# A change to a kernel

A Trainium2 kernel in raw Bass. Each change is traced through the code before it is run; then its result is given, and at the end why.

## The inputs

From the reference program:

~~~python
D_MODEL = 1024
BATCH = 1
SEQ = 256
DEPTH = 1
PLE_DIM = 256
D_POOL = 512
POOL_WINDOWS = (2, 4, 8, 16)
N_POOL_GROUPS = len(POOL_WINDOWS)
POOL_GROUP = D_POOL // N_POOL_GROUPS
D_ATTN = D_MODEL - D_POOL
N_HEADS = 8
HEAD_DIM = D_ATTN // N_HEADS
MOBA_BLOCK = 256
MOBA_TOPK = 3
Q_CHUNK = 32
NUM_BUCKETS = 32
MAX_DISTANCE = 128
D_FF = 2816
CONV_WIDTH = 3
EPS = 1e-6
D_IN = D_POOL + 3 * D_ATTN
DEPTH_2 = 2
CONV_WIDTH_2 = 512
CONV_K = 3
SWA_HEADS = 8
SWA_KV_HEADS = 2
SWA_HEAD_DIM = 64
WINDOW = 128
SWA_BLOCK = 128
GLA_HEADS = 4
GLA_DK = 64
GLA_DV = 128
GLA_GATE_RANK = 16
GLA_GATE_TAU = 16.0
GLA_CHUNK = 64
MLA_HEADS = 4
MLA_Q_RANK = 256
MLA_KV_RANK = 128
MLA_NOPE = 64
MLA_ROPE = 32
MLA_V = 128
MLA_BLOCK = 128
ROPE_THETA = 10000.0
D_FF_2 = ((-(-8 * D_MODEL // 3) + 255) // 256) * 256
ALPHA = (2.0 * DEPTH_2) ** 0.25
BETA = (8.0 * DEPTH_2) ** -0.25
LN_EPS = 1e-5
RMS_EPS = 1e-6
N_EVEN = (DEPTH_2 + 1) // 2
N_ODD = DEPTH_2 // 2
EVEN_IN = sum(EVEN_SPLITS)
def setup_inputs(seed=0):
    out = dict(first_inputs(seed))
    for name, value in second_inputs(seed + 1).items():
        if name != "x":
            out[name + "_2"] = value
    return out
def setup_inputs(seed=0):
    import zlib
    import numpy as np
    out = dict(_drawn_inputs(seed))
    spreads = {}
    factors = {'conv_b': 3.52,
     'ev_sinks_2': 8.0,
     'od_gla_w_gate_2': 3.902,
     'od_gla_b_gate_2': 8.0,
     'od_gla_norm_g_2': 8.0,
     'od_mla_q_norm_g_2': 8.0,
     'od_mla_kv_norm_g_2': 8.0}
    for name, (base, spread) in spreads.items():
        noise = np.random.default_rng([zlib.crc32(name.encode()), seed]).standard_normal(out[name].shape)
        drawn = base * np.exp(spread * noise) if base else spread * noise
        out[name] = __import__('jax').numpy.asarray(drawn.astype(out[name].dtype))
    for name, factor in factors.items():
        out[name] = (out[name] * factor).astype(out[name].dtype)
    return out
~~~

## The kernel

This version passes the check below. Parts that the changes do not touch are left out, as marked.

~~~python
from contextlib import ExitStack
import math
import numpy as np
import concourse.bass as bass
from concourse import mybir
F32 = mybir.dt.float32
F32R = mybir.dt.float32r
U8 = mybir.dt.uint8
ALU = mybir.AluOpType
ACT = mybir.ActivationFunctionType
AX_X = mybir.AxisListType.X
P = 128
# ... lines 13 to 78 left out
def build(nc, d, out):
    with ExitStack() as ctx:
# ... lines 81 to 132 left out
        ps = ctx.enter_context(nc.psum_tensor("ps", [P, 8, 512], F32))
# ... lines 134 to 165 left out
        names = """vec_loaded consts_loaded late_loaded last_consts_loaded pool_const table_ready table_copied table_stored bias_loaded
# ... lines 167 to 169 left out
            row_sq_ready row_var_ready last_loaded row_root_ready rows_dve rows_act rows_turned
# ... lines 171 to 176 left out
        S = {n: sem(n) for n in names}
# ... lines 178 to 182 left out
        def bank(b, a=0, n=512):
            return ps[:, b, a:a + n]
        def chunk(b, c):
            return ps[:, b, c * SEQ:c * SEQ + SEQ]
# ... lines 187 to 337 left out
        def _(pe):
# ... lines 339 to 355 left out
                    if i == 0 and half == 0:
                        pe.wait_ge(S["head_hi"], 1)
                    else:
                        pe.wait_ge(S["split_hi_done"], i + 1)
                    for k in range(2):
                        pe.wait_ge(S["norm_hi"], 2 * i + k + 1)
                        for c in (2 * half, 2 * half + 1):
                            product(w_hi, op_hi, c, k, start=i == 0 and k == 0 and c % 2 == 0)
                for half in range(2):
                    if i == 0 and half == 0:
                        pe.wait_ge(S["head_lo"], 1)
                    else:
                        pe.wait_ge(S["split_done"], i + 1)
                    for k in range(2):
                        for c in (2 * half, 2 * half + 1):
                            product(w_lo, op_hi, c, k)
                pe.wait_ge(S["operand_ready"], i + 1)
                for k in range(2):
                    for c in range(4):
                        m = product(w_hi, op_lo, c, k)
                given(m)
            def first_chunks(o, p, operand, hi=op_hi, lo=op_lo):
                outs = ((o, unit.n % SLOTS), (p, (unit.n + 1) % SLOTS))
                pe.wait_ge(S["split_done"], unit.at(2))
                for k in range(NCH):
                    pe.wait_ge(S["norm_hi"], 8 * operand + k + 1)
                    w = slice(k * P, k * P + P)
                    for dst, s in outs:
                        pe.matmul(dst, w_hi[:, s, w], hi[:, k, :], start=k == 0, stop=False)
                        pe.matmul(dst, w_lo[:, s, w], hi[:, k, :], start=False, stop=False)
                for k in range(NCH):
                    if k % 2 == 0:
                        pe.wait_ge(S["operand_ready"], 4 * operand + k // 2 + 1)
                    w = slice(k * P, k * P + P)
                    m = [pe.matmul(dst, w_hi[:, s, w], lo[:, k, :], start=False, stop=k == NCH - 1)
                         for dst, s in outs]
                for last in m:
                    given(last)
            def out_chunk(o, hi=op_hi, lo=op_lo, half=None, ks=range(NCH)):
                if not ks:
                    return
                s = take()
                for k in ks if half is None else range(4 * half, 4 * half + 4):
                    w = slice(k * P, k * P + P)
                    m = three(o, w_hi[:, s, w], w_lo[:, s, w], hi[:, k, :], lo[:, k, :], k == 0, k == NCH - 1)
                if k == NCH - 1:
                    given(m)
            def row_chunk(xh, xl, first, last, half=None):
                s = take()
                for t in range(2) if half is None else (half,):
                    a, b = xh[:, t * P:t * P + P], xl[:, t * P:t * P + P]
                    for f in range(2):
                        n = slice(f * 512, f * 512 + 512)
                        pe.matmul(bank(2 * t + f), a, w_hi[:, s, n], start=first, stop=False, skip_group_check=True)
                        pe.matmul(bank(2 * t + f), a, w_lo[:, s, n], start=False, stop=False, skip_group_check=True)
                        m = pe.matmul(bank(2 * t + f), b, w_hi[:, s, n], start=False, stop=last,
                                      skip_group_check=True)
                        if last and t + f < 2:
                            m.then_inc(S["acc_done"], 1)
                if half != 0:
                    given(m)
            def ple_part(o, c, k):
                s, w = take(), slice((2 * c + k) * P, (2 * c + k) * P + P)
                return three(o, w_hi[:, s, w], w_lo[:, s, w], p_hi[:, k, :], p_lo[:, k, :], k == 0, k == 1)
            def ple_with_turned_rows():
                pe.wait_ge(S["p_split"], 1)
                for c in range(2):
                    for k in range(2):
                        m = ple_part(chunk(7, c), c, k)
                m.then_inc(S["ple_done"], 1)
                for t in range(2):
                    if t:
                        ple_part(chunk(0, 0), 2, 0)
                        ple_part(chunk(0, 0), 2, 1)
                    for f in range(2):
                        pe.wait_ge(*((S["rows_dve"], t + 1) if t == f else (S["rows_act"], t + 1)))
                        for c in range(4 * f, 4 * f + 4):
                            m = pe.transpose(turned_apart(c)[:, t * P:t * P + P], y_tok[:, t, c * P:c * P + P], ident[:])
                            if t and c % 2:
                                m.then_inc(S["rows_turned"], 1)
# ... lines 436 to 449 stand in the diff
                                m.then_inc(S["rows_turned"], 1)
            def row_part(ahead, xh, xl, t, last=False):
                pe.wait_ge(S["split_done"], unit.at(ahead + 1))
                s, tok = (unit.n + ahead) % SLOTS, slice(t * P, t * P + P)
                for f in range(2):
                    n = slice(f * 512, f * 512 + 512)
                    pe.matmul(bank(2 * t + f), xh[:, tok], w_hi[:, s, n], start=False, stop=False, skip_group_check=True)
                    pe.matmul(bank(2 * t + f), xh[:, tok], w_lo[:, s, n], start=False, stop=False, skip_group_check=True)
                    m = pe.matmul(bank(2 * t + f), xl[:, tok], w_hi[:, s, n], start=False, stop=last, skip_group_check=True)
                    if last and t + f < 2:
                        m.then_inc(S["acc_done"], 1)
                if last and t:
                    m.then_inc(S["units_done"], 2)
                    unit.n += 2
            def in_chunk(xh, xl, first, last, by_bank=True, half=None, base=0):
                s = take()
                for c in range(NCH) if half is None else range(4 * half, 4 * half + 4):
                    w = slice(c * P, c * P + P)
                    m = three(chunk(base + c // 2, c % 2), w_hi[:, s, w], w_lo[:, s, w], xh, xl, first and c % 2 == 0, last,
                              skip_group_check=True)
                    if last and by_bank and c in (1, 3, 5):
                        m.then_inc(S["acc_done"], 1)
                if half != 0:
                    given(m)
            def token_unit(n, xh, xl, k0, kn, last, banks=(4, 5), between=None):
                s = take()
                for k in range(kn):
                    if k and between:
                        between()
                    w = slice(k * n, k * n + n)
                    for t in range(2):
                        tok = slice(t * P, t * P + P)
                        o = bank(banks[t], 0, n)
                        a, b = xh[:, k0 + k, tok], xl[:, k0 + k, tok]
                        pe.matmul(o, a, w_hi[:, s, w], start=k0 + k == 0, stop=False)
                        pe.matmul(o, a, w_lo[:, s, w], start=False, stop=False)
                        m = pe.matmul(o, b, w_hi[:, s, w], start=False, stop=last and k == kn - 1)
                given(m)
            def mean_of_x(o):
                x_means[0] += 1
                x_sums[0] += 1
                pe.wait_ge(S["x_summed"], x_sums[0])
                pe.wait_ge(S["mean_rounded"], 1)
                pe.matmul(o, mean_r[:], sum_hi, start=True, stop=False)
                pe.matmul(o, mean_r[:], sum_lo, start=False, stop=True).then_inc(S["x_mean"], 1)
            x_means, x_sums = [0], [0]
            def mean_from_row(o):
                x_means[0] += 1
                pe.matmul(o, w_gate[:, 256:384], proj[0:33, 2, :], start=True, stop=True).then_inc(S["x_mean"], 1)
            def token_means(b, cols):
                parts = [(col, w, src) for col, w, chunks in cols for src in chunks]
                for i, (col, w, src) in enumerate(parts):
                    src = src() if callable(src) else src
                    for t in range(2):
                        m = pe.matmul(ps[:, b, col + t:col + t + 1], src[:, t * P:t * P + P], mean_w[:, w, 0:1],
                                      start=i + t == 0, stop=i + 1 == len(parts), skip_group_check=True)
                m.then_inc(S["stat_done"], 1)
            def square_mean(b, chunks=2):
                def src(c):
                    if c == 0 or c == 4:
                        sums[0] += 2 if chunks == 2 else 1
                        pe.wait_ge(S["sq_summed"], sums[0])
                    return sq[:, c, :]
                token_means(b, [(0, 0, [lambda c=c: src(c) for c in (0, 1, 4)[:chunks]])])
            sums = [0]
            def spread(places):
                spreads[0] += 1
                pe.wait_ge(S["tok_rinv_ready"], spreads[0])
                for i, (col, b, at) in enumerate(places):
                    m = pe.transpose(bank(b, at, P), tok_rinv[:, col:col + 1].to_broadcast([P, P]), ident[:])
                m.then_inc(S["spread_done"], 1)
            spreads = [0]
            def add_residual():
                for c in range(NCH):
                    if c % 2 == 0:
                        pe.wait_ge(S["x_centred"], 12 + c // 2 + 1)
                    for t in range(2):
                        pe.matmul(ps[:, 2 * t + c // 4, c % 4 * P:c % 4 * P + P], x[:, c, t * P:t * P + P], ident[:],
                                  start=False, stop=False, is_transpose=True, skip_group_check=True)
            norms = [0]
            def feed_forward(operand, free, scaled, shifted=True, final=False):
                hi, lo, n = (op_hi_wide, op_lo_wide, SEQ + 2) if shifted else (op_hi, op_lo, SEQ)
                def up(c):
                    out_chunk(bank(4 + 2 * c, 0, n), hi, lo)
# ... lines 534 to 623 left out
                pe.wait_ge(S["mix_ready"], mixed)
                for e in range(2):
                    for j in range(3):
                        m = pe.transpose(bank(6 + e, j * P, P), pair_logit[:, g % 2, e, j * P:j * P + P], ident[:])
                m.then_inc(S["pair_turned"], 1)
            def pair_values(g, v):
                pe.wait_ge(S["pair_copied"], g + 1)
                rows, t = (slice(0, 64), slice(64, 128)), pair_probT[:, g % 2]
                for e in range(2):
                    pe.matmul(ps[rows[e], 6, 384:512], v(e, 0), t[:, e, 0:P], start=True, stop=True, skip_group_check=True)
                for e in range(2):
                    pe.matmul(ps[rows[e], 7, 384:512], v(e, 0), t[:, e, P:SEQ], start=True, stop=False, skip_group_check=True)
                for e in range(2):
                    m = pe.matmul(ps[rows[e], 7, 384:512], v(e, 1), t[:, e, SEQ:384], start=False, stop=True,
                                  skip_group_check=True)
                m.then_inc(S["pair_summed"], 1)
            def row_filler(c, mixed, half=None):
                pe.wait_ge(S["mix_ready"], mixed)
                row_chunk(mix_hi[:, c, :], mix_lo[:, c, :], c == 0, c == 7, half=half)
            def mix_filler(c, mixed, half=None):
                pe.wait_ge(S["mix_ready"], mixed)
                in_chunk(mix_hi[:, c, :], mix_lo[:, c, :], c == 0, c == 7, half=half)
            pe.wait_ge(S["pool_const"], 3)
            for _ in range(5):
                pe.matmul(bank(4, 0, 3 * P), mean_w[:, 0, :], mean_w[:].rearrange("p a b -> p (a b)"),
                          start=True, stop=True)
            for i in range(4):
                head_unit(i)
            pe.wait_ge(S["pool_const"], 4)
            square_mean(6)
            pe.wait_ge(S["consts_loaded"], 16 * len(consts))
            pe.matmul(ps[0:HEADS, 7, 0:384], rel[:], strip, start=True, stop=True).then_inc(S["table_ready"], 1)
            for c in range(4, 12):
                if c >= 8:
                    pe.wait_ge(S["evac"], EV_IN + c - 3)
                if c == 4:
                    out_chunk(in_out(c), half=0)
                    spread([(0, 6, SEQ), (1, 6, SEQ + P)])
                    out_chunk(in_out(c), half=1)
                else:
                    out_chunk(in_out(c))
            def moba_scores(p):
                pair_scores(p, lambda e: proj[e * 64:e * 64 + 64, 4 + p, :], lambda e: proj[e * 64:e * 64 + 64, 8 + p, :])
            def moba_values(p):
                pair_values(p, lambda e, t: vtok[:, t, p * P + e * 64:p * P + e * 64 + 64])
            for i in range(4):
                if i == 3:
                    pe.wait_ge(S["evac"], EV_IN + 12)
                    moba_scores(0)
                token_unit(512, op_hi, op_lo, 2 * i, 2, i == 3, banks=(6, 7))
                if i == 1:
                    pe.wait_ge(S["late_loaded"], 16 * len(late_consts))
                    pe.wait_ge(S["pooled"], 1)
                    for g in range(4):
                        m = pe.matmul(chunk(g // 2, g % 2), wpool[:, g, :], proj[:, g, :], start=True, stop=True)
                    m.then_inc(S["pool_mixed"], 1)
            moba_scores(1)
            row_filler(0, 4)
            pe.wait_ge(S["evac"], EV_IN + 14)
            pair_turn(0, 4)
            moba_scores(2)
            row_filler(1, 4)
            moba_values(0)
            row_filler(2, 4)
            pair_turn(1, 5)
            moba_scores(3)
            row_filler(3, 4)
            moba_values(1)
            row_filler(4, 5, 0)
            pair_turn(2, 6)
            row_filler(4, 5, 1)
            moba_values(2)
            row_filler(5, 6)
            pair_turn(3, 7)
            row_filler(6, 7, 0)
            moba_values(3)
            row_filler(6, 7, 1)
            row_filler(7, 8)
            ple_with_turned_rows()
            feed_forward(1, ("x_chunk", 8), 1, shifted=False)
# ... lines 704 to 711 stand in the diff
                    pe.wait_ge(S["sig_done"], c - 3)
                if c == 0:
                    first_chunks(chunk(gate_bank(0), 0), chunk(gate_bank(1), 0), 2, mix_hi, mix_lo)
                    pe.wait_ge(S["x_chunk"], 16)
                elif c > 1:
                    out_chunk(chunk(gate_bank(c), 0), mix_hi, mix_lo)
            for c in range(18):
                if c >= 4:
                    pe.wait_ge(S["evac"], EV_EVEN + c - 3)
                if c == 2:
                    pe.wait_ge(S["sig_done"], 8)
                if c == 0:
                    pe.wait_ge(S["sig_done"], 6)
                    first_chunks(chunk(0, 0), chunk(1, 0), 3)
                elif c > 1:
                    out_chunk(chunk(c % 4, 0))
                if c == 8:
                    mean_of_x(chunk(6, 0))
            def swa_scores(p):
                pair_scores(4 + p, lambda e: proj[e * 64:e * 64 + 64, 12 + p, :], lambda e: swa_k[e * 64:e * 64 + 64, :])
            def swa_values(p):
                pair_values(4 + p, lambda e, t: vtok[:, t, e * 64:e * 64 + 64])
            pe.wait_ge(S["evac"], EV_EVEN + 17)
            swa_scores(0)
            pe.wait_ge(S["evac"], EV_EVEN + 18)
            mix_filler(0, 12)
            pe.wait_ge(S["x_mean_copied"], 1)
            for t in range(2):
                m = pe.transpose(bank(6, t * P, P), swa_v[:, t * P:t * P + P], ident[:])
            m.then_inc(S["v_turned"], 1)
            swa_scores(1)
            mix_filler(1, 12)
            pe.wait_ge(S["evac"], EV_EVEN + 19)
            pair_turn(4, 12)
            swa_scores(2)
            mix_filler(2, 12)
            swa_values(0)
            mix_filler(3, 12, 0)
            pair_turn(5, 13)
            swa_scores(3)
            mix_filler(3, 12, 1)
            swa_values(1)
            mix_filler(4, 13)
            pair_turn(6, 14)
            mix_filler(5, 14, 0)
            swa_values(2)
            mix_filler(5, 14, 1)
            pair_turn(7, 15)
            mix_filler(6, 15, 0)
            swa_values(3)
            mix_filler(6, 15, 1)
            mix_filler(7, 16)
            feed_forward(4, ("z_ready", 4), 2)
            first, second = slice(0, 64), slice(64, 128)
            def span_pair(i):
                if i == 0:
                    pe.wait_ge(S["spans_rounded"], 1)
                    pe.wait_ge(S["gate_split"], 1)
                else:
                    pe.wait_ge(S["fade"], 2 * i)
                for a in range(2):
                    for t in range(2):
                        at = 2 * i + (2 * t if i == 3 else 0)
                        both = spans[:, at:at + 2, :].rearrange("p l k -> p (l k)")
                        own = slice(t * SEQ + a * P, t * SEQ + a * P + P)
                        pe.matmul(chunk(6 + a, t), log_hi[:, own], both, start=True, stop=False)
                        m = pe.matmul(chunk(6 + a, t), log_lo[:, own], both, start=False, stop=True)
                m.then_inc(S["span_done"], 1)
            def diagonal():
                pe.wait_ge(S["evac"], EV_ODD + 5)
                for b in range(4):
                    for h, r in enumerate((first, second)):
                        m = pe.matmul(bank(4 + h, b * P, P), key_query[r, b * P:b * P + P],
                                      key_query[r, 512 + b * P:512 + b * P + P], start=True, stop=True)
                m.then_inc(S["level_done"], 1)
            def level(i):
                pe.wait_ge(S["faded"], i)
                pe.wait_ge(S["level_kept"], i)
                kq, m = faded[i % 2], LEVELS[i]
                for b in range(4):
# ... lines 792 to 837 left out
            token_unit(512, mix_hi, mix_lo, 0, 2, False, banks=(2, 3), between=latent_means)
# ... lines 839 to 929 left out
        def _(act):
            own = Chain(act, S["act_step"])
            unit, split, head_count, hidden = (Cursor() for _ in range(4))
            def split_hi(between=None):
# ... lines 934 to 937 left out
                if centred(split.n):
# ... lines 939 to 941 left out
                    if between:
                        between()
# ... lines 944 to 954 left out
            def step(ahead=True, between=None):
                if ahead:
                    split_hi(between)
                unit.n += 1
# ... lines 959 to 1029 left out
            def pair_attention(g, values_ready, sink=False):
# ... lines 1031 to 1040 left out
                if sink:
                    step(between=lambda: pair_copy(g + 2))
# ... lines 1043 to 1288 left out
        def _(dve):
# ... lines 1290 to 1319 left out
            def step(ahead=True):
                if ahead:
                    split_lo()
                unit.n += 1
# ... lines 1324 to 1365 left out
            def post_norm(n, gain, eps, operand=None):
# ... lines 1367 to 1370 left out
                def scaled_row(t, f):
                    dve.wait_ge(S["row_root_ready"], 2 * n + t + 1)
                    dve.tensor_scalar(y_tok[:, t, f * 512:f * 512 + 512], bank(2 * t + f), row_root[:, t:t + 1], None,
                                      ALU.mult).then_inc(S["rows_dve"], 1)
# ... lines 1375 to 1430 left out
            def layer_norm(gain, shift, layer, between=None):
# ... lines 1432 to 1437 left out
                if between:
                    between()
# ... lines 1440 to 1769 left out
            layer_norm("ln_ffn_g", "ln_ffn_b", 0, between=split_lo_left)
# ... lines 1771 to 1808 left out
                    copy_rinv(6)
                unit_done()
                dst, b = proj[:, places[c], :], odd_bank(c)
                if c < 8:
                    chained(dve.tensor_tensor(dst, chunk(b, 0), rinv[:, 0:SEQ], ALU.mult))
                    m = dve.tensor_scalar(dst, dst, bank(b, SEQ, 1), 0.125 if c in (1, 2) else 1.0, ALU.add, ALU.mult)
                    if c == 0:
                        chained(m)
                        m = dve.memset(proj[32:33, 2, :], 1.0)
                else:
                    own.done(dve.tensor_tensor(dst, chunk(b, 0), rinv[:, 0:SEQ], ALU.mult))
                    m = dve.tensor_copy(shift_col[:, c - 8:c - 7], bank(b, SEQ, 1))
                m.then_inc(S["evac"], 1)
                if c == 3:
                    scaled_x(0)
                    scaled_x(1)
                if c == 4:
                    dve.wait_ge(S["softplus_done"], 1)
                    dve.scalar_tensor_tensor(log_gate, bank(7), 0.0, soft, ALU.min, ALU.subtract).then_inc(S["gate_summed"], 1)
                    scaled_x(2)
                    dve.wait_ge(S["gate_hi"], 1)
                    dve.tensor_tensor(log_lo, log_gate, fp(log_hi), ALU.subtract).then_inc(S["gate_split"], 1)
                    scaled_x(3)
                if c >= 5:
                    if c == 5:
                        keep(0)
                    faded_pair(c - 4)
                    if c > 5:
                        keep(c - 5)
                if c == 7:
                    for i in range(4):
                        dve.wait_ge(S["vop_hi"], i + 1)
                        dve.tensor_tensor(pair(mix_lo, i), pair(x, i), fp(pair(mix_hi, i)), ALU.subtract
                                          ).then_inc(S["vop_lo"], 1)
                if c == 8:
                    own.done(dve.tensor_tensor(turned_k[:, 0, :], proj[lo_q, 2, :], cos, ALU.mult))
                    chained(dve.tensor_tensor(turned_k[:, 1, :], proj[hi_q, 2, :], sin, ALU.mult))
                    chained(dve.tensor_tensor(turned_k[:, 2, :], turned_k[:, 0, :], turned_k[:, 1, :], ALU.add))
                    own.done(dve.tensor_copy(mk[lo_q, :, :], over(turned_k[:, 2, :], 4)))
            step()
            hand_statistic(0, RMS_EPS)
            faded_pair(6)
            keep(5)
            step()
            faded_pair(7)
            dve.wait_ge(S["spread_done"], stats.n)
            dve.tensor_copy(rinv[:], bank(0)).then_inc(S["rinv_ready"], 1)
            dve.wait_ge(S["rinv_ready"], 1)
            for j in range(2):
                own.done(dve.scalar_tensor_tensor(y[:, j, :], proj[:, j, :], vcol("q_g", j), rinv[:, 0:SEQ],
                                                  ALU.mult, ALU.mult))
            dve.scalar_tensor_tensor(y[:, 2, :], proj[:, 3, :], vcol("kv_g", 0), rinv[:, SEQ:512],
                                     ALU.mult, ALU.mult).then_inc(S["mla_normed"], 1)
            keep(6)
            step()
            faded_pair(8)
            dve.wait_ge(S["mla_hi"], 1)
            dve.tensor_tensor(op_lo[:, 4:7, :], y[:, 0:3, :], fp(op_hi[:, 4:7, :]), ALU.subtract
                              ).then_inc(S["mla_split"], 1)
            keep(7)
            step()
            keep(8)
            step()
            split_lo()
            turned, scale = sq[lo_q, 4:8, :], MLA_QK ** -0.5
            unit_done()
            for b in range(2):
                own.done(dve.scalar_tensor_tensor(mq[lo_q, 2 * b:2 * b + 2, :],
                                                  ps[lo_q, b, :].rearrange("p (c t) -> p c t", c=2), scale, over(cos, 2),
                                                  ALU.mult, ALU.mult))
                own.done(dve.scalar_tensor_tensor(turned[:, 2 * b:2 * b + 2, :],
                                                  ps[hi_q, b, :].rearrange("p (c t) -> p c t", c=2), scale, over(sin, 2),
                                                  ALU.mult, ALU.mult))
            own.settle()
            dve.tensor_tensor(mq[lo_q, :, :], mq[lo_q, :, :], turned, ALU.add).then_inc(S["rope_done"], 1)
            def gla_gate(a):
                dve.wait_ge(S["gr_done"], 2 + 2 * a)
                o, gr = gla_o[:, a, :], proj[:, 8 + 2 * a:10 + 2 * a, :].rearrange("p c t -> p (c t)")
                chained(dve.tensor_tensor(o, o, gr, ALU.mult))
            hand_statistic(4, RMS_EPS)
# ... lines 1889 to 1895 stand in the diff
                    gla_gate(1)
                dve.scalar_tensor_tensor(gla_o[:, a, :], gla_o[:, a, :], vcol("gla_g", 0), bank(2 + a), ALU.mult, ALU.mult
# ... lines 1898 to 1903 stand in the diff
            step()
            step()
            pair_shift(9, causal, False)
            pair_scale(8, False)
            pair_scale(9, False)
            dve.wait_ge(S["mla_mix_hi"], 1)
            dve.tensor_tensor(mix_lo[:, 4:6, :], ps[:, 4:6, 0:SEQ], fp(mix_hi[:, 4:6, :]), ALU.subtract
                              ).then_inc(S["mix_ready"], 2)
            step()
            step()
            step()
            dve.wait_ge(S["pair_summed"], 10)
            put_mix(6, 2, ps[:, 4:6, 0:SEQ])
            step()
            step()
            step()
            layer_norm("ln_mix_g", "ln_mix_b", 1)
            feed_forward(False, late=2, scaled_by=ALPHA)
            last_layer_norm(2)
            assert unit.n == UNITS and split.n == UNITS, (unit.n, split.n)
def units_of(w, per_chunk):
    k, n = w.shape
    t = w.reshape(k // P, P, n // P, P)
    if per_chunk == "out":
        return t.transpose(2, 1, 0, 3).reshape(n // P, P, k)
    return t.transpose(0, 1, 2, 3).reshape(k // P, P, n)
def by_pairs(u):
    return u.reshape(4, P, 4, 2, P).transpose(2, 1, 0, 3, 4).reshape(4, P, UNIT)
def token_units(w):
    k, n = w.shape
    per = UNIT // n
    return w.reshape(k // P // per, per, P, n).transpose(0, 2, 1, 3).reshape(-1, P, UNIT)
def feed_forward_units(w_gate, w_up, w_down):
    g, u, dn = units_of(w_gate, "out"), units_of(w_up, "out"), units_of(w_down, "in")
    order = [g[0], u[0], g[1], u[1]]
    for j in range(2, NFF):
        order += [dn[j - 2], g[j], u[j]]
    return np.stack(order + [dn[NFF - 2], dn[NFF - 1]])
def stream_of(i):
    zero = lambda k, n: np.zeros((k, n), np.float32)
    ple = units_of(i["w_ple"][0], "out").reshape(2, 4, P, PLE).transpose(0, 2, 1, 3).reshape(2, P, UNIT)
    w = i["w_in"][0]
    parts = [by_pairs(units_of(w[:, 0:512], "out")), units_of(w[:, 512:1536], "out"), token_units(w[:, 1536:]), units_of(i["w_out"][0], "in"),
             ple[:1], feed_forward_units(i["w_up"][0][:, :D_FF], i["w_up"][0][:, D_FF:], i["w_down"][0]),
             ple[1:], units_of(i["w_ple_gate"][0], "out")]
    pairs = np.concatenate([np.arange(h * 64, h * 64 + 64) for c in range(4) for h in (c, 4 + c)])
    w = i["ev_w_in_2"][0]
    parts += [units_of(np.concatenate([w[:, 0:1536], w[:, 1536:2048][:, pairs], w[:, 2048:2176]], 1), "out"),
              token_units(w[:, 2176:]),
              units_of(i["ev_w_out_2"][0][np.concatenate([np.arange(512), 512 + pairs])], "in"),
              feed_forward_units(i["ffn_w_gate_2"][0], i["ffn_w_up_2"][0], i["ffn_w_down_2"][0])]
    w = i["od_w_in_2"][0]
    gq, gk, gv, low, gr, cq, ckv, kr = np.split(w, np.cumsum([256, 256, 512, 16, 512, 256, 128])[:7], axis=1)
    turned = lambda t: np.concatenate([t[:, 16:], t[:, :16]], 1)
    mean = np.full((D, 1), 1.0 / D, np.float32)
    misc = np.concatenate([low, mean, zero(D, 47), kr, turned(kr)], 1)
    gr = units_of(gr, "out")
    parts += [units_of(np.concatenate([misc, gq, gk, cq, ckv], 1), "out"), gr[:2], token_units(gv)]
    uq, ukv = i["od_mla_w_uq_2"][0], i["od_mla_w_ukv_2"][0]
    q = [np.concatenate([uq[:, h * 96:h * 96 + 96], turned(uq[:, h * 96 + 64:h * 96 + 96])], 1) for h in range(MLA_H)]
    q = np.concatenate(q, 1)
    kk = [ukv[:, h * 192:h * 192 + 64] for h in range(MLA_H)] + [zero(P, 256)]
    vv = [ukv[:, h * 192 + 64:h * 192 + 192] for h in range(MLA_H)]
    parts += [np.concatenate([q[:P], q[P:]], 1)[None], gr[2:], np.concatenate(kk + vv, 1)[None],
              units_of(i["od_w_out_2"][0], "in"),
              feed_forward_units(i["ffn_w_gate_2"][1], i["ffn_w_up_2"][1], i["ffn_w_down_2"][1])]
    return np.ascontiguousarray(np.concatenate(parts, 0))
def columns(v):
    return v.reshape(-1, P).T
def vectors_of(i):
    gla = i["od_gla_norm_g_2"][0]
    parts = [columns(i[n][0]) for n in ("g_mix_post", "g_ffn_pre", "g_ffn_post", "pool_scale")]
    parts += [columns(i["conv_w"][0].reshape(-1)), columns(i["conv_b"][0]), columns(i["ev_conv_w_2"][0].reshape(-1))]
    parts += [columns(i[n].reshape(-1)) for n in ("ln_mix_g_2", "ln_mix_b_2", "ln_ffn_g_2", "ln_ffn_b_2",
                                                  "od_gla_norm_g_2", "od_mla_q_norm_g_2",
                                                  "od_mla_kv_norm_g_2")]
    parts.append(np.tile(i["ev_sinks_2"].reshape(1, 8), (P, 1)))
    return np.ascontiguousarray(np.concatenate(parts, 1))
def constants():
    dist = 255 - np.arange(384)
# ... lines 1984 to 2044 left out
~~~

## The check

Each version is built for the chip and then run in the instruction-level simulator with its race detector on. The run must end, and the outputs must be finite and agree with the reference within bounds. A version can fail by a data race, a semaphore race, a deadlock, NaN or inf, wrong values, a read of memory that it has not written, or a refusal by the build. The simulator fills memory that was never written with NaN and refuses most reads of bytes that still belong to an earlier tile.

## Change 1, to the kernel above

~~~diff
--- before.py
+++ after.py
@@ -436,14 +436,17 @@
                 ple_part(chunk(0, 1), 3, 0)
                 m = ple_part(chunk(0, 1), 3, 1)
                 given(m)
-            def turn_rows(n):
+            def turn_rows(n, between):
                 for f in range(2):
                     for t in range(2):
                         if f == 0 and t == 1:
                             pe.wait_ge(S["rows_act"], 3)
                         else:
-                            pe.wait_ge(S["rows_dve"], 2 + (2, 3)[f])
+                            pe.wait_ge(S["rows_dve"], 2 + (1, 3)[f])
                         for c in range(4 * f, 4 * f + 4):
+                            if c == 2 and t == 0:
+                                between()
+                                pe.wait_ge(S["rows_dve"], 4)
                             m = pe.transpose(ps[:, c // 2, c % 2 * SEQ + t * P:c % 2 * SEQ + t * P + P],
                                              y_tok[:, t, c * P:c * P + P], ident[:])
                             if t and c % 2:
@@ -704,8 +707,7 @@
             for c in range(3):
                 for k in range(2):
                     ple_part(chunk(6 + c // 2, c % 2), c, k)
-            turn_rows(1)
-            ple_part(chunk(7, 1), 3, 0)
+            turn_rows(1, between=lambda: ple_part(chunk(7, 1), 3, 0))
             given(ple_part(chunk(7, 1), 3, 1))
             for c in range(NCH):
                 if c >= 4:
@@ -1889,7 +1891,6 @@
             step()
             dve.wait_ge(S["gla_copied"], 1)
             gla_gate(0)
-            step()
             dve.wait_ge(S["spread_done"], stats.n)
             for a in range(2):
                 if a:
@@ -1898,6 +1899,7 @@
                                          ).then_inc(S["gla_normed"], 1)
                 dve.wait_ge(S["gla_normed"], a + 1)
                 put_mix(2 * a, 2, gla_o[:, a, :].rearrange("p (c t) -> p c t", c=2), op_hi, op_lo)
+            step()
             step()
             causal = over(masks[:, 0, :], 2)
             pair_shift(8, causal, False)
~~~

### Trace

1. Hunks in order.
 - `turn_rows` takes a `between` callable. The wait for f=0, t=0 falls from `rows_dve` 4 to 3. At c == 2, t == 0 it calls `between()` and then waits for `rows_dve` 4. This touches PSUM banks 0 and 1 and `y_tok`.
 - The call site passes `ple_part(chunk(7, 1), 3, 0)` as `between`. This touches bank 7, `w_hi`/`w_lo`, `p_hi`/`p_lo`.
 - On Vector, a `step()` (`split_lo()` plus `unit.n += 1`) leaves the place between `gla_gate(0)` and the `spread_done` wait.
 - It returns after the loop over a, following `put_mix`. This touches `split_done` timing, `gla_o` and the weight slots.

2. Waits of `turn_rows`, by hand. Old: (f0,t0) `rows_dve` 4; (f0,t1) `rows_act` 3; f1 `rows_dve` 5. New: (f0,t0) 2+1 = 3, then 4 before c=2; (f0,t1) `rows_act` 3; f1 2+3 = 5. `if c == 2 and t == 0` holds once, since f=1 has c from 4 to 7.

3. Which rows does count 3 cover? `scaled_row(t, f)` reads `bank(2 * t + f)` and writes `y_tok[:, t, f*512:...]`. In norm 0, Vector made two increments, (0,0) and (1,1), as the selection in `ple_with_turned_rows` shows. Norm 1 has three Vector increments, 3, 4, 5, and one Scalar increment, 3. The latter guards (f0,t1), thus (1,0). Vector therefore owns (0,0), (0,1), (1,1). The lines calling `scaled_row` for norm 1 are left out; ascending f within t=0 gives 3 = (0,0), 4 = (0,1).

4. First trip: c=0,1 write bank 0, columns 0:128 and 256:384, reading `y_tok[:, 0, 0:256]`. Count 3 covers both that source and Vector's read of bank 0. Vector may still be reading bank 1, a different bank, so there is no collision.

5. Middle trip: c=2,3 write bank 1, the accumulator of (0,1). `pe.wait_ge(S["rows_dve"], 4)` stands before the transpose, so bank 1 has been read. For t=1, `rows_act` 3 supplies `y_tok[:, 1, 0:512]`. Last trips: c=4..7 write banks 2 and 3, freed by `rows_act` 3 and `rows_dve` 5.

6. Does the moved product spoil an accumulation? `ple_part(chunk(7,1),3,0)` starts a group in bank 7; the group at chunk(7,0) has already received both of its k. By the Trainium skill's PSUM page, a first matmul clears bits only in its own bank and leaves data. The intervening transposes land in banks 0 to 3, so (3,1) adds onto intact bank 7 bits.

7. Could the product block? Its `take()` and weight slot match the six parts just issued, and `given` still comes once, after (3,1). The slot is held until then. The lambda takes no arguments and `between()` passes none. Only one call of `turn_rows` is shown, and it is updated.

8. Vector hunk: can delayed splitting starve TensorE? Odd-layer units: eight misc/q/k/latent (0–7), gr 8–9, gv 10–13, uq 14, gr 15–16, ukv 17, w_out 18–25. The Vector steps after the uq `unit_done()` number 11 = 2+1+8, so the count agrees. After the step preceding `gla_gate(0)`, unit.n = 16; with lookahead L, units through 15+L are split. The moved step splits 16+L.

9. What must TensorE reach meanwhile? `gla_gate(1)` waits `gr_done` 4, needing unit 16: L of 1 is enough. `spread_done` may follow ukv, unit 17, which would need L of 2. Unit 18 multiplies mix chunk 0, which `put_mix(0, ...)` produces after that same spread, so the old order could not require unit 18 first. A loop needs L = 1 and a spread after ukv. SLOTS and TensorE's order here are left out. `first_chunks` demands two split units at once, so L is at least 1; nothing printed shows a cycle.

10. Could Scalar starve? Its high split may need a raw buffer freed by Vector's low split; the delay is one unit. The buffer counts are left out, and no printed line closes a cycle.

11. Data order on Vector. `gla_gate` ends in `chained(...)`, and with the step gone the multiply into `gla_o` follows the `spread_done` wait and reads `bank(2 + a)` as before. `gla_normed` is still waited before `put_mix`. The step count is unchanged, so the final `assert unit.n == UNITS` holds.

12. Weighing. The riskiest new access is the transpose into bank 0 at count 3, closed by `rows_dve` 3 given the (0,0)-first order; bank 1 is closed by the wait for 4. The remaining risk is a deadlock from the delayed split, or a race if the hidden row order differs. A pass is the forecast.

Verdict before the run: it passes the check (chance of passing: 77 in 100).

### Result

The version passed the check. It also gave the right result on a Trainium2 chip.

## Why change 1 passed

A near version failed with a data race:

~~~text
PsumBankConflict: PSUM bank conflict (core 0): PE WRITE(ps) and the earlier DVE READ(ps) both use PSUM bank 1, partitions 0-31, and nothing orders them: the earlier instruction is DVE instruction #420 and engine PE is only synchronized with DVE instructions through #419.
[cut]
~~~

From that version to this one:

~~~diff
--- before.py
+++ after.py
@@ -443,12 +443,13 @@
                             pe.wait_ge(S["rows_act"], 3)
                         else:
-                            pe.wait_ge(S["rows_dve"], 2 + (3 if t else f + 1))
+                            pe.wait_ge(S["rows_dve"], 2 + (1, 3)[f])
                         for c in range(4 * f, 4 * f + 4):
+                            if c == 2 and t == 0:
+                                between()
+                                pe.wait_ge(S["rows_dve"], 4)
                             m = pe.transpose(ps[:, c // 2, c % 2 * SEQ + t * P:c % 2 * SEQ + t * P + P],
                                              y_tok[:, t, c * P:c * P + P], ident[:])
                             if t and c % 2:
                                 m.then_inc(S["rows_turned"], 1)
-                        if f == 0 and t == 0:
-                            between()
             def row_part(ahead, xh, xl, t, last=False):
                 pe.wait_ge(S["split_done"], unit.at(ahead + 1))
~~~

The lowered first wait in `turn_rows` is where this could most easily break. Transposes c=0,1 write bank 0, and c=2,3 write bank 1 through `ps[:, c // 2, ...]`. Bank 1 holds the sums that Vector's `scaled_row(0, 1)` reads as `bank(2 * t + f)`. Count 3 of `rows_dve` releases only bank 0. The line `pe.wait_ge(S["rows_dve"], 4)`, placed before c=2, holds TensorE until bank 1 has been read.

The near version waited for `2 + (3 if t else f + 1)`, which is 3 at f=0, t=0. It then ran c=0 to 3 without another wait, and called `between()` only afterwards. Its message names a TensorE write and a Vector read in bank 1. DVE #420 is unordered because TensorE was synchronized only through #419. Likely #419 is the (0,0) row and #420 the (0,1) row.

The deciding rule is in the message and in the Trainium skill's PSUM page: two engines on one bank and quadrant need an order. Banks 2 and 3 stay covered by `rows_act` 3 and `rows_dve` 5. The moved product starts its group in bank 7, where chunk(7, 0) already has both parts. On Vector, the moved `step()` delays one split; the run completed, so it closes no cycle.

The trace in hindsight. The forecast was right. Steps 4 and 5 decided it: count 3 frees bank 0, and the wait for 4 stands before the first write to bank 1. Step 3 guessed ascending f within t=0 from left-out calls; the near version's message supports it, since the read of bank 1 is the Vector instruction just after the last synchronized one. Steps 8 to 10 rested on the left-out slot count, TensorE order and Scalar splits. Their counts hold (11 steps after the uq unit, unit.n = 16), and the completed run settles the deadlock doubt they left open.

To carry over. When a semaphore wait before a loop over PSUM banks is lowered, list which bank each count releases, and check that a further wait stands before the first write to each later bank.
